# A change to a kernel

A Trainium2 kernel in raw Bass. Each change is traced through the code before it is run; then its result is given, and at the end why.

## The inputs

From the reference program:

~~~python
D_MODEL = 1024
BATCH = 1
SEQ = 1024
DEPTH = 1
N_ATTN_HEADS = 8
HEAD_DIM = 64
ATTN_WIDTH = N_ATTN_HEADS * HEAD_DIM
CONV_GROUPS = 8
CONV_WIDTH = 512
CONV_K = 3
D_FF = 4 * D_MODEL
PLE_DIM = 256
Q_BLOCK = 128
EPS = 1e-6
SPLIT_SIZES = (ATTN_WIDTH, ATTN_WIDTH, ATTN_WIDTH, CONV_WIDTH, CONV_WIDTH, CONV_WIDTH, D_MODEL, D_MODEL)
SPLIT_POINTS = tuple(int(v) for v in np.cumsum(SPLIT_SIZES)[:-1])
D_IN = sum(SPLIT_SIZES)
DEPTH_2 = 2
N_MEM = 256
BLOCK_Q = 128
MIX_WIDTH = D_MODEL
MEM_WIDTH = D_MODEL // 4
MAIN_WIDTH = MIX_WIDTH - MEM_WIDTH
MEM_HEADS = 4
MEM_DIM = MEM_WIDTH // MEM_HEADS
MLA_V = 64
MLA_HEADS = MAIN_WIDTH // MLA_V
MLA_NOPE = 64
MLA_ROPE = 32
MLA_QK = MLA_NOPE + MLA_ROPE
Q_LORA = 384
KV_LORA = 256
ROPE_THETA = 10000.0
MAX_POS_OFFSET = 4096
FOX_DIM = 64
FOX_HEADS = MAIN_WIDTH // FOX_DIM
N_A = (DEPTH_2 + 1) // 2
N_B = DEPTH_2 // 2
A_IN = Q_LORA + KV_LORA + MLA_ROPE + MEM_WIDTH + MIX_WIDTH
_drawn_inputs = setup_inputs
def setup_inputs(seed=0):
    out = dict(first_inputs(seed))
    for name, value in second_inputs(seed + 1).items():
        if name != "x":
            out[name + "_2"] = value
    return out
def setup_inputs(seed=0):
    import zlib
    import numpy as np
    out = dict(_drawn_inputs(seed))
    spreads = {}
    factors = {'g_ple': 8.0,
     'norm_pre_2': 5.145,
     'norm_post_2': 7.744,
     'mem_norm_2': 8.0,
     'q_norm_a_2': 8.0,
     'kv_norm_a_2': 8.0}
    for name, (base, spread) in spreads.items():
        noise = np.random.default_rng([zlib.crc32(name.encode()), seed]).standard_normal(out[name].shape)
        drawn = base * np.exp(spread * noise) if base else spread * noise
        out[name] = __import__('jax').numpy.asarray(drawn.astype(out[name].dtype))
    for name, factor in factors.items():
        out[name] = (out[name] * factor).astype(out[name].dtype)
    return out
~~~

## The kernel

This version passes the check below. Parts that the changes do not touch are left out, as marked.

~~~python
from contextlib import ExitStack
import numpy as np
import concourse.bass as bass
from concourse import mybir
F32 = mybir.dt.float32
F32R = mybir.dt.float32r
I32 = mybir.dt.int32
ALU = mybir.AluOpType
ACT = mybir.ActivationFunctionType
AX = mybir.AxisListType
P = 128
S = 1024
D = 1024
KT = D // P
HALF = 512
# ... lines 16 to 21 left out
MLA_HEADS = 12
FOX_PAIRS = 6
# ... lines 24 to 28 left out
UNITS = 27
C_ID, C_ONE, C_TRI, C_REST = 0, 128, 256, 384
C_MASK01, C_CAP, C_NEG = 512, 768, 1024
C_HEAD = 1536
# ... lines 33 to 39 stand in the diff
V_BGA, V_BGC = 85, 93
V_CONV = 101
V_BF = 113
N_VEC = 114
N_SLABS = {"sb": 3 * SB_PAIRS, "conv": 3 * CONV_TILES, "mix": 3 * KT, "wo": KT,
           "mlp": 4 * (FF // FF_CHUNK), "ple": 2 + KT, "mem": 8,
           "a_in": 2 + 3 + 2 + 1, "mla": MLA_HEADS, "a_gate": KT, "a_out": KT,
           "b_in": 3, "fox": 3 * FOX_PAIRS, "b_gate": KT, "b_out": KT}
TOTAL_SLABS = sum(N_SLABS.values())
# ... lines 49 to 55 left out
        before = self.now(what)
# ... lines 57 to 60 left out
def program(nc, wall, vecs, consts, xt, pt, memt, pos, spill_x, spill_o, spill_out, spill_gate, out):
    ctx = ExitStack()
    def sb(name, shape, dt):
        return ctx.enter_context(nc.sbuf_tensor(name, shape, dt))
    def sem(name):
        return ctx.enter_context(nc.semaphore(name))
    con = sb("con", [P, N_CONST], F32)
    vec = sb("vec", [P, N_VEC], F32)
    tri_r = sb("tri_r", [P, P], F32R)
    rest_r = sb("rest_r", [P, P], F32R)
# ... lines 71 to 77 stand in the diff
    wl = sb("wl", [P, 2, KT, P], F32R)
    with nc.sbuf_tensor("xold_t", [P, KT, S], F32) as xold_t, nc.sbuf_tensor("z_t", [P, KT, S], F32) as z_t:
        pass
    with ExitStack() as second:
        qa2_h, qa2_l, ka2_h, ka2_l = (second.enter_context(nc.sbuf_tensor(n, [P, S], F32R))
                                      for n in ("qa2_h", "qa2_l", "ka2_h", "ka2_l"))
        v1_b = second.enter_context(nc.sbuf_tensor("v1_b", [P, 8, P], F32R))
        vl_a, vl_b = (second.enter_context(nc.sbuf_tensor(n, [P, 8, 64], F32R)) for n in ("vl_a", "vl_b"))
        dg = second.enter_context(nc.sbuf_tensor("dg", [P, 2, HALF], F32R))
        inv = [second.enter_context(nc.sbuf_tensor(f"inv{i}", [P, HALF], F32)) for i in range(2)]
# ... lines 88 to 93 left out
    def at(unit, name, shape, dt, extra=0):
        with ExitStack() as s:
            if unit or extra:
                s.enter_context(nc.sbuf_tensor(name + "_below", [P, unit * UNIT // 4 + extra // 4], F32))
# ... lines 98 to 156 left out
    ka_h, ka_l = at(5, "ka_h", [P, S], F32R), at(6, "ka_l", [P, S], F32R)
    kvf = at(7, "kvf", [P, S], F32)
    v1_a = at(15, "v1_a", [P, 8, P], F32R)
    qa, ka = ((qa_h, qa_l), (qa2_h, qa2_l)), ((ka_h, ka_l), (ka2_h, ka2_l))
# ... lines 161 to 164 left out
    trig = at(18, "trig", [P, S], F32)
    qf = at(19, "qf", [P, S], F32)
    ang = [at(22, "ang0", [P, S], F32), at(19, "ang1", [P, S], F32), at(18, "ang2", [P, S], F32)]
    posi = at(15, "posi", [P, S], I32)
    fkb, fkx, fqb, fqx = ([at(u + 4 * i, f"{n}{i}", [P, S], F32R) for i in range(2)]
# ... lines 170 to 174 left out
    fq_base, fdg = at(1, "fq_base", [P, S], F32), at(2, "fdg", [P, 2, HALF], F32R)
    finv = [at(3, f"finv{i}", [P, HALF], F32, 2048 * i) for i in range(2)]
# ... lines 177 to 182 left out
    ps = ctx.enter_context(nc.psum_tensor("ps", [P, 2, S], F32))
    aux = ctx.enter_context(nc.psum_tensor("aux", [P, 2, HALF], F32))
    row = aux[:, :, :].rearrange("p a b -> p (a b)")
    ob = ctx.enter_context(nc.psum_tensor("ob", [P, 2, HALF], F32))
    init_in, p_in, m_in, pos_in, xold_in = map(sem, ("init_in", "p_in", "m_in", "pos_in", "xold_in"))
    x_in = [sem(f"x_in{k}") for k in range(KT)]
    raw_in, out_in = [sem(f"raw_in{i}") for i in range(2)], [sem(f"out_in{i}") for i in range(4)]
    ot_out, spill_done, end_out = map(sem, ("ot_out", "spill_done", "end_out"))
    w_high, w_split, slab_begun, work_done = map(sem, ("w_high", "w_split", "slab_begun", "work_done"))
    work_free = [sem(f"work_free{i}") for i in range(2)]
    act_end, dve_end, act_chain, dve_chain = map(sem, ("act_end", "dve_end", "act_chain", "dve_chain"))
    const_ready, pads_ready, acc_ready = map(sem, ("const_ready", "pads_ready", "acc_ready"))
    high_ready, tile_ready, tile_split = map(sem, ("high_ready", "tile_ready", "tile_split"))
    sq_ready, sq_used, rt_ready, rs_ready = map(sem, ("sq_ready", "sq_used", "rt_ready", "rs_ready"))
    msq_ready, macc_ready, mstat_done = map(sem, ("msq_ready", "macc_ready", "mstat_done"))
    nt_ready, nh_ready, norm_ready = map(sem, ("nt_ready", "nh_ready", "norm_ready"))
    upd_ready, final_ready = map(sem, ("upd_ready", "final_ready"))
    ln_ready, sp_ready, sph_ready, spl_ready = map(sem, ("ln_ready", "sp_ready", "sph_ready", "spl_ready"))
    tri_done, d_ready, pwh_ready, pwl_ready = map(sem, ("tri_done", "d_ready", "pwh_ready", "pwl_ready"))
    av_done, oh_ready, o_ready = map(sem, ("av_done", "oh_ready", "o_ready"))
    abs_ready, ea_ready, pw_ready, rest_done = map(sem, ("abs_ready", "ea_ready", "pw_ready", "rest_done"))
    z_done, z_free, piece_done, piece_free = map(sem, ("z_done", "z_free", "piece_done", "piece_free"))
    op_left, o_in = map(sem, ("op_left", "o_in"))
    nm_ready, pn_ready, pt_done = map(sem, ("nm_ready", "pn_ready", "pt_done"))
    pth_ready, ptl_ready, oa_done, oa_taken = map(sem, ("pth_ready", "ptl_ready", "oa_done", "oa_taken"))
    table_ready, sin_ready, qn_ready, rope_ready = map(sem, ("table_ready", "sin_ready", "qn_ready", "rope_ready"))
# ... lines 209 to 214 stand in the diff
    qh_ready, ql_ready, kvf_ready, kh_ready, kl_ready, vh_ready, vl_ready = \
        map(sem, ("qh_ready", "ql_ready", "kvf_ready", "kh_ready", "kl_ready", "vh_ready", "vl_ready"))
    fpiece_done, fpiece_free = map(sem, ("fpiece_done", "fpiece_free"))
    ms_done, ms_free = map(sem, ("ms_done", "ms_free"))
    fq_ready, fk_ready, fbias_ready, fqx_ready, fkx_ready, fvh_ready, fvl_ready = \
        map(sem, ("fq_ready", "fk_ready", "fbias_ready", "fqx_ready", "fkx_ready", "fvh_ready", "fvl_ready"))
    gate_out, gate_in = [sem(f"gate_out{i}") for i in range(2)], sem("gate_in")
    silu_ready, mem_o_in, g_made = map(sem, ("silu_ready", "mem_o_in", "g_made"))
# ... lines 223 to 228 left out
    SB_UNITS = []
    for pair in range(SB_PAIRS):
# ... lines 231 to 239 left out
        pair, u = divmod(step, NU // SB_PAIRS)
# ... lines 241 to 251 left out
    def a_units(step):
        return [divmod(u, KT) for u in range(A_UNITS * step, A_UNITS * (step + 1))] if step < MEM_STEPS else []
# ... lines 254 to 257 left out
    B_ACT = {1: "shift", 2: "abs", 3: "exp", 4: "ln", 9: "q", 10: "k", 15: "vt", 16: "v"}
    B_DVE_FIRST = {1: "ones", 5: "out q", 7: "ones v", 9: "out k", 10: "bias row low", 11: "key row", 12: "low q", 13: "out v",
                   16: "other key row"}
# ... lines 261 to 267 stand in the diff
    Y_STEPS = {MLA_LAST + i: m for i, m in ((0, 0), (1, 1), (2, 2), (4, 3), (5, 4), (7, 7), (9, 6))}
    G_STEPS = {2 * N_HT * (p + 1) + AV_LAG + 2: p for p in range(MLA_HEADS // 2 - 1)}
# ... lines 270 to 278 stand in the diff
    FOX_PARTS = {a + i: (piece, *ks) for a, piece in ((0, "v"), (9, "q"), (16, "k"))
                 for i, ks in enumerate(((0, 2), (2, 3), (3, 4), (4, 5), (5, 6), (6, 8)))}
    FOX_PARTS[7] = ("vt", 0, 8)
# ... lines 282 to 284 left out
    def fox_step(step, table):
        pair, c = divmod(step + FOX_AHEAD, 2 * N_HT)
        return (table[c], pair + 1) if c in table and pair + 1 < FOX_PAIRS else (None, 0)
# ... lines 288 to 290 left out
        pair, j = divmod(step, 2 * N_HT)
# ... lines 292 to 298 left out
    LO, HI = slice(0, 64), slice(64, P)
    @block.sync
    def _(sp):
        sp.dma_start(con[:], consts).then_inc(init_in, 16)
# ... lines 303 to 319 left out
    def _(pool):
        def split(s, slab_words):
            loaded, begun, high = slab_words
# ... lines 323 to 326 left out
            pool.wait_ge(w_high, high)
# ... lines 328 to 345 left out
    def _(pe):
# ... lines 347 to 359 left out
        def proj(w, sl, ks, rh, rl, n=S, ready=None, read=None):
# ... lines 361 to 374 left out
        def product(ks, rh, rl, n=S, ready=None, sl=None, read=None):
# ... lines 376 to 379 left out
        def two_products(rh, rl, ready, begun=True, between=None, lead=0, order=tuple(range(KT))):
            if not lead:
                slabs, slots = [slab(), slab()], [work()[1], work()[1]]
            else:
                slabs, slots = [slab()], [work()[1]]
# ... lines 385 to 410 left out
        def transposes(src, n, slab_next=False):
# ... lines 412 to 515 left out
        def logits(u):
            pair, chunk, kb, first, n = SB_UNITS[u]
# ... lines 518 to 539 left out
        def av(u):
            pair, chunk, kb, first, n = SB_UNITS[u]
# ... lines 542 to 563 left out
        for step in range(NU + 3):
# ... lines 565 to 597 left out
        norm_row(S, slab_next=True)
# ... lines 599 to 622 left out
        pe.matmul(ob[:, 1, 0:8], zero_r[:, :].bitcast(F32), ones[:, 0:8], start=True, stop=True,
                  skip_group_check=True).then_inc(slab_begun, 1)
# ... lines 625 to 648 left out
        def mem_scores(layer, n, dst):
# ... lines 650 to 652 left out
            for qi in range(2):
                q0 = c * 256 + qi * P
                (qh, ql), (kh, kl) = [q[:, h % 2, q0:q0 + P] for q in pads[h // 2]], (km_h[layer], km_l[layer])
                for j, (l, r) in enumerate(((qh, kh), (qh, kl), (ql, kh))):
                    m = pe.matmul(dst[:, qi * N_MEM:(qi + 1) * N_MEM], l, r[:, h // 2, :], start=(j == 0), stop=(j == 2),
                                  skip_group_check=True)
# ... lines 659 to 735 left out
        tile_sums(2, S, 1, slab_next=True)
# ... lines 737 to 760 left out
        def latent_kv(h):
            pe.wait_ge(qn_ready, h + 1)
            pe.wait_ge(rope_ready, h + 1)
# ... lines 764 to 774 left out
        def softmax(heads, mx, max_operands, max_ready, parts, parts_ready, value_operands, value_ready, dgs):
            T, M, G = t.take("tiles", heads * N_HT), t.take("maxima", 8 * heads), t.take("sums", 2 * heads)
            def maximum(h, i):
                n, keys = 8 * h + i, (i + 1) * P
                if n > 0:
                    pe.wait_ge(mx_free, M + n)
                if i == 0:
                    max_ready(h)
                q, k = max_operands(h)
                for a, b in widths(keys):
                    pe.matmul(ps[:, mx, a:b], q[:, i * P:(i + 1) * P], k[:, a:b], start=True, stop=(b < keys),
                              skip_group_check=True)
                pe.matmul(ps[:, mx, keys - P:keys], id_r[:, :], neg_q, start=False, stop=True,
                          skip_group_check=True).then_inc(mx_done, 1)
            def scores(u):
                h, i = divmod(u, N_HT)
                c, kb, n0 = HEAD_TILES[i]
                if u >= 2:
                    pe.wait_ge(ph_ready, T + u - 1)
# ... lines 794 to 809 stand in the diff
                g, last = 2 * h + c, kb == 4 * c + 3
                if i == 0:
                    value_ready(h)
                if kb == 0 and g >= 2:
                    pe.wait_ge(ot_made, G + g - 1)
                pe.wait_ge(ph_ready, T + u + 1)
                ph, pl = px_h[u % 4][:, n0:HALF], px_l[u % 4][:, n0:HALF]
                v_ones, v_low = value_operands(h, kb)
                pe.matmul(ob[:, g % 2, n0:HALF], v_ones, ph, start=(kb == 0), stop=False, skip_group_check=True)
                pe.matmul(ob[0:64, g % 2, n0:HALF], v_low, ph, start=False, stop=False, skip_group_check=True)
# ... lines 820 to 835 stand in the diff
                for j, (lw, r) in enumerate(((wh, hh), (wh, hl), (wl, hh))):
                    for a in (0, HALF):
                        m = pe.matmul(ps[:, slot, a:a + HALF], lw[:, sl, k, :], r[:, k, a:a + HALF],
# ... lines 839 to 851 left out
        last_gate(sl, slot, range(5))
        latent_kv(0)
        t.fresh = True
# ... lines 855 to 870 stand in the diff
                    latent_kv(h + 1)
                elif i == 6:
# ... lines 873 to 878 stand in the diff
            if a == 0:
                if number > 0:
                    pe.wait_ge(fpiece_free, number)
# ... lines 882 to 901 left out
        heads = 2 * FOX_PAIRS
        def fox_max_ready(h):
            pe.wait_ge(fq_ready, h + 1)
            pe.wait_ge(fk_ready, h + 1)
            pe.wait_ge(fbias_ready, h + 1)
# ... lines 907 to 913 stand in the diff
        for step in range(-FOX_AHEAD, heads * N_HT + AV_LAG):
            if step == AV_LAG:
# ... lines 916 to 930 stand in the diff
    vcol = lambda c, rows=slice(0, P): vec[rows, c:c + 1]
    ccol = lambda c, rows=slice(0, P): con[rows, c:c + 1]
    @block.scalar
    def _(act):
# ... lines 935 to 943 left out
        def chain(ins):
            ins.then_inc(act_chain, 1)
            act.wait_ge(act_chain, t.next(act_chain))
        def copy(out_, in_, scale=1.0):
            return act.activation(out_, in_, ACT.Copy, scale=scale)
        def take_out(dst, func=ACT.Copy, n=S, **kw):
            w, slot = work()
            act.activation(dst, ps[:, slot, 0:n], func, **kw).then_inc(work_free[slot], 1)
            return w
        def square(src, n=S):
# ... lines 954 to 956 left out
            act.activation(sq[i % 2][:, 0:n], src, ACT.Square).then_inc(sq_ready, 1)
        def roots(n, d, bank=0, late=0):
            act.wait_ge(sq_used, t.now(sq_used) - late)
            act.activation(rt[bank][:, 0:n // P], ob[:, bank, 0:n // P], ACT.Sqrt, bias=ccol(C_EPS), scale=1.0 / d).then_inc(rt_ready, 1)
        def norm_stats(src, ktiles, n, d, ready=None):
# ... lines 962 to 966 left out
        def take_out_with_square(dst):
            w, slot = work()
            square(ps[:, slot, :])
            copy(dst, ps[:, slot, :]).then_inc(work_free[slot], 1)
        def norm_tiles(ktiles, n, dst, between=None, tmp=nt):
            for k in range(ktiles):
                act.wait_ge(nt_ready, t.next(nt_ready))
                copy(dst[:, k, :], tmp[k % 2][:, 0:n]).then_inc(nh_ready, 1)
# ... lines 975 to 979 left out
        def q_pair(q):
            w, slot = work()
            copy(q[LO, 0, :], ps[LO, slot, :], SCALE_64)
            copy(q[HI, 1, :], ps[HI, slot, :], SCALE_64).then_inc(high_ready, 1)
# ... lines 984 to 987 left out
        def sb_take(piece, pair, slot, free):
            if piece == "q":
                q = pads[pair % 2][0]
                copy(q[LO, 0, :], ps[LO, slot, :], SCALE_64)
                copy(q[HI, 1, :], ps[HI, slot, :], SCALE_64).then_inc(high_ready, 1)
            elif piece == "k":
                copy(ks[pair % 2][0][:, :], ps[:, slot, :]).then_inc(high_ready, 1)
# ... lines 995 to 1001 left out
        for step in range(NU + 4):
# ... lines 1003 to 1046 left out
            piece, _, tiles, pair, number = sb_piece(step)
# ... lines 1048 to 1200 left out
        def memory_attention(layer, src, ot, extra):
# ... lines 1202 to 1207 left out
            for step in range(MEM_STEPS + 1):
# ... lines 1209 to 1217 left out
                if step > 0:
# ... lines 1219 to 1221 left out
                    if c == 0 and h == 2:
                        act.wait_ge(ot_out, t.now(ot_out))
                    copy(ot[(LO, HI)[h % 2], c * 256:(c + 1) * 256], ob[0:64, o % 2, 0:256]).then_inc(oa_taken, 1)
                    if c == 3 and h % 2 == 1:
                        act.wait_ge(oa_taken, t.now("oa"))
                        act.dma_start(spill_out[MAIN_TILES + h // 2], ot[:, :]).then_inc(ot_out, 16)
# ... lines 1228 to 1249 left out
        def gates_of_b():
            barrier(act, t, act_end)
            act.wait_ge(ot_out, t.now(ot_out))
# ... lines 1253 to 1257 left out
            for m in range(KT):
# ... lines 1259 to 1262 left out
                copy(y_h[:, m, :], gt_late[m % 2][:, :]).then_inc(high_ready, 1)
# ... lines 1264 to 1273 left out
        act.dma_start(posi[HI, :], pos.partition_broadcast(64)).then_inc(pos_in, 16)
# ... lines 1275 to 1280 left out
        act.activation(trig[HI, :], ang[1][HI, :], ACT.Sin).then_inc(sin_ready, 1)
        roots(S, 384, 0, late=1)
        square(ckv_t[:, 1, :])
        act.wait_ge(ot_out, 32)
        act.wait_ge(gate_out[0], 16 * 3)
# ... lines 1286 to 1293 stand in the diff
            act.wait_ge(q_done, h + 1)
            if h > 0:
                act.wait_ge(ql_ready, h)
            copy(qf[LO, :], ps[LO, LATENT, :], SCALE_MLA).then_inc(qn_ready, 1)
# ... lines 1298 to 1304 stand in the diff
                act.wait_ge(kl_ready, h)
            copy(kvf[:, :], ps[:, LATENT, :]).then_inc(kvf_ready, 1)
        def latent_k_high(h):
            act.wait_ge(kvf_ready, h + 1)
            copy(ka[h % 2][0][LO, :], kvf[LO, :]).then_inc(kh_ready, 1)
        def latent_v_high(h):
# ... lines 1311 to 1323 stand in the diff
                h, i = divmod(u, N_HT)
                g = 2 * h + HEAD_TILES[i][0]
                return g, sums[g % 2][(LO, HI)[h % 2], :]
            def exponential(u):
                n0 = HEAD_TILES[u % N_HT][2]
                act.wait_ge(st_done, T + u + 1)
                if u >= 4:
                    act.wait_ge(pl_ready, T + u - 3)
                act.activation(px[u % 4][:, n0:HALF], aux[:, u % 2, n0:HALF], ACT.Exp).then_inc(ex_ready, 1)
            def high_part(u):
                n0 = HEAD_TILES[u % N_HT][2]
                if u >= 4:
                    act.wait_ge(at_done, T + u - 3)
                act.activation(px_h[u % 4][:, n0:HALF], aux[:, u % 2, n0:HALF], ACT.Exp).then_inc(ph_ready, 1)
            def log_sum(u):
                g, dst = of_chunk(u)
                act.wait_ge(at_done, T + u + 1)
                if g >= 2:
                    act.wait_ge(ot_made, G + g - 1)
                act.activation(dst, ob[HI, g % 2, :], ACT.Ln).then_inc(ls_ready, 1)
            def inverse_sum(u):
# ... lines 1345 to 1350 stand in the diff
                    exponential(step)
                if last_of_chunk(done, heads):
# ... lines 1353 to 1361 stand in the diff
                sent = step - AV_LAG - 3
                if last_of_chunk(sent, heads) and sent % (2 * N_HT) == 2 * N_HT - 1:
                    pair = sent // (2 * N_HT)
                    act.wait_ge(ot_made, G + 4 * pair + 4)
                    act.dma_start(spill_out[pair], ot[:, :]).then_inc(ot_out, 16)
                    t.take(ot_out, 16)
# ... lines 1368 to 1372 left out
        latent_kv(0)
        latent_k_high(0)
        latent_v_high(0)
        evacuated(w7)
# ... lines 1377 to 1387 stand in the diff
                copy(ka2_h[HI, :], ka_h[HI, :].bitcast(F32))
            if step >= 0 and h + 1 < MLA_HEADS and i in parts:
                parts[i](h + 1)
# ... lines 1391 to 1401 left out
        last.then_inc(high_ready, 1)
# ... lines 1403 to 1409 left out
        act.preload_act_table_set("natural_log_exp_and_others")
        def fox_out(piece, pair):
            act.wait_ge(fpiece_done, fox_number(piece, pair) + 1)
# ... lines 1413 to 1419 stand in the diff
            act.wait_ge(fpiece_free, fox_number("vt" if what == "v" else what, pair) + 1)
            if what == "v":
                if h >= 2:
                    act.wait_ge(at_done, fox_base + N_HT * (h - 1))
                copy(fv1[h % 2][:, :, 0:64], fvr[pair % 2][:, :, h % 2 * 64:h % 2 * 64 + 64]).then_inc(fvh_ready, 1)
                return
            if h >= 2:
                act.wait_ge(st_done, fox_base + N_HT * (h - 1))
            if what == "q":
                copy(fqb[h % 2][rows, :], fqr[rows, :]).then_inc(fq_ready, 1)
            else:
                copy(fkb[h % 2][rows, :], fkr[rows, :]).then_inc(fk_ready, 1)
# ... lines 1432 to 1451 left out
        for step in range(-FOX_AHEAD, 2 * FOX_PAIRS * N_HT + AV_LAG + 5):
# ... lines 1453 to 1463 left out
    def _(dve):
# ... lines 1465 to 1476 left out
        def chain(ins):
            dve.wait_ge(dve_chain, link(ins))
        def low(dst, src, hi):
            return dve.tensor_tensor(dst, src, hi.bitcast(F32), ALU.subtract)
        def low_out(dst, hi, slot_src, slot):
            dve.wait_ge(high_ready, t.next(high_ready))
# ... lines 1483 to 1487 left out
        def square_adder(ktiles, late=1, last=None):
            first = t.take("sq", ktiles)
            total = acc if ktiles == KT else cq_acc
            def add(k):
                if k == 1:
# ... lines 1493 to 1495 left out
                    dve.tensor_tensor(total[:, :], sq[first % 2][:, :], sq[(first + 1) % 2][:, :], ALU.add).then_inc(sq_used, 2)
                elif 1 < k < ktiles - late:
                    dve.wait_ge(sq_ready, first + k + 1)
                    dve.wait_ge(sq_used, first + k)
                    dve.tensor_tensor(total[:, :], total[:, :], sq[(first + k) % 2][:, :],
                                      ALU.add).then_inc(last if last is not None and k == ktiles - 1 else sq_used, 1)
            return add
        def add_squares(ktiles):
            add = square_adder(ktiles)
            for k in range(1, ktiles - 1):
                add(k)
        def norm_tiles(src, ktiles, n, gain, hi, lo, between=None, tmp=nt):
            base = t.take(norm_ready, ktiles)
            for k in range(ktiles + 1):
# ... lines 1510 to 1514 left out
                if k > 0:
                    dve.wait_ge(nh_ready, t.next(nh_ready))
                    low(lo[:, k - 1, :], tmp[(k - 1) % 2][:, 0:n], hi[:, k - 1, :]).then_inc(norm_ready, 1)
                    if between:
                        between(k - 1)
        def norm(src, ktiles, n, gain, hi, lo, bank=0):
            norm_row(n, bank)
            norm_tiles(src, ktiles, n, gain, hi, lo)
        def update(ysrc, xsrc, dst, gain, ready=upd_ready, low_part=None, squares=None):
# ... lines 1524 to 1527 left out
            def added(k, linked):
                dve.wait_ge(dve_chain, linked)
                dve.tensor_tensor(dst[:, k, :], xsrc[:, k, :], ysrc[:, k, :], ALU.add).then_inc(ready, 1)
# ... lines 1531 to 1543 left out
        def q_pair(q_high, q_low):
            w, slot = work()
            dve.wait_ge(high_ready, t.next(high_ready))
            for h, rows in ((0, LO), (1, HI)):
                i = dve.scalar_tensor_tensor(out=q_low[rows, h, :], in0=ps[rows, slot, :], scalar=SCALE_64,
                                             in1=q_high[rows, h, :].bitcast(F32), op0=ALU.mult, op1=ALU.subtract)
            i.then_inc(work_free[slot], 1)
        dve.wait_ge(init_in, 32)
        for dst, c in ((tri_r, C_TRI), (rest_r, C_REST), (id_r, C_ID)):
# ... lines 1553 to 1559 stand in the diff
        norm(x_t, KT, S, V_PRE, hh, hl)
        def sb_take(piece, pair, slot, free):
            if piece == "v":
                return
            dve.wait_ge(high_ready, t.next(high_ready))
            if piece == "q":
                q_high, q_low = pads[pair % 2]
                for h, rows in ((0, LO), (1, HI)):
                    i = dve.scalar_tensor_tensor(out=q_low[rows, h, :], in0=ps[rows, slot, :], scalar=SCALE_64,
                                                 in1=q_high[rows, h, :].bitcast(F32), op0=ALU.mult, op1=ALU.subtract)
                i.then_inc(free, 1)
            elif piece == "k":
                low(ks[pair % 2][1][:, :], ps[:, slot, :], ks[pair % 2][0][:, :]).then_inc(free, 1)
# ... lines 1573 to 1578 left out
        for step in range(NU + 4):
            a, m, b = step, step - 1, step - 2
            if 0 <= b < NU:
                pair, chunk, kb, first, n = SB_UNITS[b]
# ... lines 1583 to 1591 left out
            if 0 <= m < NU:
                n = SB_UNITS[m][4]
                dve.wait_ge(sph_ready, m + 1)
                low(sp_l[m % 3][:, :, 0:n], eb[m % 3][:, :, 0:n], sp_h[m % 2][:, :, 0:n]).then_inc(spl_ready, 1)
            if a < NU:
                pair, chunk, kb, first, n = SB_UNITS[a]
# ... lines 1598 to 1613 left out
            if 0 <= b < NU:
                n = SB_UNITS[b][4]
                dve.wait_ge(pwh_ready, b + 1)
                low(pw_l[b % 3][:, :, 0:n], zb[b % 3][:, :, 0:n], pw_h[:, :, 0:n]).then_inc(pwl_ready, 1)
# ... lines 1618 to 1624 left out
            piece, _, tiles, pair, number = sb_piece(step)
# ... lines 1626 to 1829 left out
        def gates_of_b():
            barrier(dve, t, dve_end)
            tiles = 2 * KT
            for m in range(KT):
# ... lines 1834 to 1841 left out
                dve.wait_ge(high_ready, t.next(high_ready))
                low(y_l[:, m, :], g, y_h[:, m, :]).then_inc(tile_split, 1)
# ... lines 1844 to 1877 left out
        chain(dve.tensor_scalar(a1, a1, ccol(C_SHIFT, HI), None, ALU.add))
# ... lines 1879 to 1881 left out
        chain(dve.tensor_tensor(ps[HI, slot, :], ps[HI, slot, :], a_row[HI, :], ALU.mult))
        dve.wait_ge(sin_ready, t.next(sin_ready))
        chain(dve.tensor_scalar(trig[96:P, :], trig[96:P, :], ccol(C_SIGN, slice(96, P)), None, ALU.mult))
        rope(slot, qf).then_inc(work_free[slot], 1)
# ... lines 1886 to 1904 stand in the diff
        def latent_v_low(h):
            dve.wait_ge(vh_ready, h + 1)
# ... lines 1907 to 1913 stand in the diff
                dve.wait_ge(mx_done, M + n + 1)
                if n >= 4:
                    dve.wait_ge(dg_ready, M + n - 3)
                dve.tensor_reduce(nm[:, n % 4:n % 4 + 1], ps[:, mx, 0:(i + 1) * P], AX.X, ALU.max, negate=True).then_inc(mx_free, 1)
            def low_part(u):
                n0 = HEAD_TILES[u % N_HT][2]
                dve.wait_ge(ph_ready, T + u + 1)
                if u >= 4:
# ... lines 1922 to 1930 stand in the diff
                u = step - AV_LAG - 1
                if not last_of_chunk(u, heads):
                    return
                h, i = divmod(u, N_HT)
                c = HEAD_TILES[i][0]
                g, rows = 2 * h + c, (LO, HI)[h % 2]
                dve.wait_ge(inv_ready, G + g + 1)
                if g % 4 == 0:
                    ot_free(g // 4)
                dve.tensor_tensor(ot[rows, c * HALF:(c + 1) * HALF], ob[0:64, g % 2, :], sums[g % 2][rows, :],
                                  ALU.mult).then_inc(ot_made, 1)
            return tile, weighted
# ... lines 1943 to 1948 left out
        def gated(m):
            if m < MAIN_TILES:
                dve.wait_ge(ot_made, 4 * m + 4)
# ... lines 1952 to 1958 left out
        def y_low(m):
            dve.wait_ge(high_ready, t.next(high_ready))
            low(y_l[:, m, :], gate_t[:, m, :], y_h[:, m, :]).then_inc(tile_split, 1)
# ... lines 1962 to 1969 stand in the diff
                dve.tensor_copy(ka2_l[HI, :], ka_l[HI, :].bitcast(F32))
            if step == 1:
                dve.memset(v1[1][:, :, 64:P].bitcast(F32), 1.0)
            if step >= 0 and h + 1 < MLA_HEADS and i in parts:
                parts[i](h + 1)
            weighted(step)
            if step in G_STEPS:
# ... lines 1977 to 1984 left out
        dve.wait_ge(high_ready, t.next(high_ready))
# ... lines 1986 to 1996 left out
        def forget(what):
# ... lines 1998 to 2017 left out
            elif what == "key row":
                key_row(fkb[0], HI)
# ... lines 2020 to 2023 left out
            else:
                move, piece = what.split()
                if move == "out":
# ... lines 2027 to 2033 stand in the diff
            if what == "bias":
                if h >= 2:
                    dve.wait_ge(st_done, fox_base + N_HT * (h - 1))
                dve.tensor_scalar(fqb[h % 2][other, :], fq_base[other, :], ccol(C_HEAD + h, other), None,
                                  ALU.mult).then_inc(fbias_ready, 1)
            elif what == "q":
                dve.wait_ge(fq_ready, h + 1)
                dve.tensor_copy(fqx[h % 2][rows, :], fqb[h % 2][rows, :].bitcast(F32))
                low(fqx[h % 2][other, :], fqr[rows, :], fqb[h % 2][rows, :]).then_inc(fqx_ready, 1)
            elif what == "k":
                dve.wait_ge(fk_ready, h + 1)
                dve.tensor_copy(fkx[h % 2][other, :], fkb[h % 2][rows, :].bitcast(F32))
                low(fkx[h % 2][rows, :], fkr[rows, :], fkb[h % 2][rows, :]).then_inc(fkx_ready, 1)
# ... lines 2047 to 2050 left out
        def fox_out(piece, pair, by_row=f_row):
# ... lines 2052 to 2056 left out
            else:
                if piece == "k":
                    dve.wait_ge(fkx_ready, 2 * pair)
                dst = fkr if piece == "k" else fvt
# ... lines 2061 to 2066 left out
        for step in range(-FOX_AHEAD, 2 * FOX_PAIRS * N_HT + AV_LAG + 2):
# ... lines 2068 to 2084 left out
def tiles_of(w):
    k, m = w.shape[0] // P, w.shape[1] // P
    return w.reshape(k, P, m, P).transpose(2, 1, 0, 3)
def padded(w, cols):
    full = np.zeros((w.shape[0], P), np.float32)
    for at, a, b in cols:
        full[:, at:at + b - a] = w[:, a:b]
    return full
def weight_stream(w_in, w_attn_out, w_conv_out, w_o, w_up, w_down, w_ple_gate, w_ple_proj, w_mem_kv,
                  w_out, w_in_a, w_q_up_a, w_kv_up_a, w_in_b):
    slabs = []
    win = tiles_of(w_in)
    for pair in range(SB_PAIRS):
# ... lines 2098 to 2119 left out
    slabs += list(tiles_of(padded(w_in_a, [(64, 640, 672), (96, 656, 672), (112, 640, 656)])))
    gates_late = list(tiles_of(w_in_a[:, 1696:1952]))
    slabs.append(gates_late[0])
    for h in range(MLA_HEADS):
        q = tiles_of(padded(w_q_up_a, [(0, 96 * h, 96 * h + 96), (96, 96 * h + 80, 96 * h + 96), (112, 96 * h + 64, 96 * h + 80)]))[0]
        kv = tiles_of(w_kv_up_a[:, P * h:P * (h + 1)])[0]
        slabs.append(np.concatenate([q, kv, np.zeros((P, 3, P), np.float32)], 1))
        if h == 0:
# ... lines 2128 to 2134 stand in the diff
    slabs += list(tiles_of(w_in_b[:, 2572:3596])) + list(tiles_of(w_out[1]))
    assert len(slabs) == TOTAL_SLABS
    return np.ascontiguousarray(np.stack(slabs))
def vectors(gains, b_gate, w_conv, b_f):
    v = np.zeros((P, N_VEC), np.float32)
    for at, g in gains:
# ... lines 2141 to 2148 stand in the diff
    i = np.arange(P)
    before = i[:, None] < i[None, :]
    c[:, C_ID:C_ID + P] = np.eye(P)
    c[:, C_ONE:C_ONE + P] = 1.0
    c[:, C_TRI:C_TRI + P] = ~before
    c[:, C_REST:C_REST + P] = before
    c[:, C_MASK01 + P:C_MASK01 + 256] = before
    c[:, C_CAP:C_CAP + P] = NEG
    c[:, C_CAP + P:C_CAP + 256] = np.where(before, -NEG, NEG)
# ... lines 2158 to 2166 stand in the diff
    inv = (np.float32(10000.0) ** (-np.arange(half, dtype=np.float32) / half)).astype(np.float32)
    c[64:, C_INV] = np.tile(inv, 4)
    c[64:96, C_OFF], c[64:96, C_SHIFT] = 0.25, np.pi / 2
# ... lines 2170 to 2200 left out
~~~

## The check

Each version is built for the chip and then run in the instruction-level simulator with its race detector on. The run must end, and the outputs must be finite and agree with the reference within bounds. A version can fail by a data race, a semaphore race, a deadlock, NaN or inf, wrong values, a read of memory that it has not written, or a refusal by the build. The simulator fills memory that was never written with NaN and refuses most reads of bytes that still belong to an earlier tile.

## Change 1, to the kernel above

~~~diff
--- before.py
+++ after.py
@@ -33,7 +33,8 @@
 C_INV, C_OFF, C_SIGN, C_SHIFT = 1548, 1549, 1550, 1551
 C_EPS = 1552
 C_QH, C_QL, C_QONE, C_KH, C_KL, C_KONE = 1553, 1554, 1555, 1556, 1557, 1558
-N_CONST = 1560
+C_FIRST = 1560
+N_CONST = 1592
 V_PRE, V_POST, V_MLP, V_POSTMLP, V_PLE = 0, 8, 16, 24, 32
 V_PRE2, V_POST2, V_MEM = 40, 56, 72
 V_QN, V_KVN = 80, 83
@@ -71,7 +72,7 @@
     id_r = sb("id_r", [P, P], F32R)
     neg_r = sb("neg_r", [P, 2, 256], F32R)
     zero_r = sb("zero_r", [P, P], F32R)
-    ones_r = sb("ones_r", [P, P], F32R)
+    first_r = sb("first_r", [P, 32], F32R)
     neg_flat = neg_r[:, :, :].rearrange("p a b -> p (a b)")
     raw = sb("raw", [P, 2, KT, P], F32)
     wh = sb("wh", [P, 2, KT, P], F32R)
@@ -209,6 +210,7 @@
     rope_made = sem("rope_made")
     row_done, ple_ready, gate_tile = map(sem, ("row_done", "ple_ready", "gate_tile"))
     mx_done, mx_free, dg_ready = map(sem, ("mx_done", "mx_free", "dg_ready"))
+    mrow_done, mrow_ready = map(sem, ("mrow_done", "mrow_ready"))
     st_done, ex_ready, ph_ready, pl_ready, at_done = map(sem, ("st_done", "ex_ready", "ph_ready", "pl_ready", "at_done"))
     ls_ready, inv_ready, ot_made = map(sem, ("ls_ready", "inv_ready", "ot_made"))
     q_done, kv_done, vt_done = map(sem, ("q_done", "kv_done", "vt_done"))
@@ -261,7 +263,7 @@
     B_DVE_LAST = {5: "log", 6: "scan", 7: "high", 8: "low", 9: "bias row", 10: "key base", 11: "bias", 13: "low k"}
     HEAD_TILES = [(c, kb, max(kb * P - c * HALF, 0)) for c in range(2) for kb in range(4 * c + 4)]
     N_HT = len(HEAD_TILES)
-    AV_LAG, MLA_LEAD, FOX_LEAD = 2, 5, 5
+    AV_LAG, LEAD = 2, 5
     LATENT, MLA_MAX, FOX_MAX = 0, 1, 0
     MLA_LAST = (MLA_HEADS - 1) * N_HT
     A_ORDER = (0, 1, 2, 3, 4, 7, 6, 5)
@@ -270,9 +272,18 @@
     G_STEPS.update({MLA_LAST - 2: 7, MLA_LAST - 1: 6})
     G_ORDER = (0, 1, 2, 3, 4, 7, 6, 5)
     FETCH_STEP = MLA_LAST - N_HT + 6
-    def maximum_of(step, lead, heads):
-        h, i = divmod(step + lead, N_HT)
-        return (h, i) if i < 8 and h < heads else (None, None)
+    MAX_AHEAD = {-5: (0, 1), -4: (2,), -3: (3,), -2: (4,), -1: (5,), 0: (6,), 1: (7,)}
+    ROW_AHEAD = {-2: 0, 2: 1}
+    def of_head(step, table, heads, nothing):
+        for h in (max(step, 0) // N_HT, step // N_HT + 1):
+            if h < heads and step - h * N_HT in table:
+                return h, table[step - h * N_HT]
+        return None, nothing
+    def maxima_of(step, heads):
+        h, blocks = of_head(step, MAX_AHEAD, heads, ())
+        return [(h, i) for i in blocks]
+    def row_of(step, heads):
+        return of_head(step, ROW_AHEAD, heads, 0)
     def last_of_chunk(u, heads):
         return 0 <= u < heads * N_HT and HEAD_TILES[u % N_HT][1] == 4 * HEAD_TILES[u % N_HT][0] + 3
     FOX_AHEAD = 5
@@ -794,16 +805,21 @@
                 if i == 0:
                     parts_ready(h)
                 if kb == 0:
-                    pe.wait_ge(dg_ready, M + 8 * h + 4 * c + 4)
+                    pe.wait_ge(mrow_ready, G + 2 * h + c + 1)
                 st = aux[:, u % 2, n0:HALF]
                 for j, (k, q) in enumerate(parts(h)):
-                    pe.matmul(st, k[:, kb * P:(kb + 1) * P], q[:, c * HALF + n0:(c + 1) * HALF],
-                              start=(j == 0), stop=False, skip_group_check=True)
-                m = pe.matmul(st, ones_r[:, :], dgs[:, c, n0:HALF], start=False, stop=(kb < 4 * c), skip_group_check=True)
+                    m = pe.matmul(st, k[:, kb * P:(kb + 1) * P], q[:, c * HALF + n0:(c + 1) * HALF],
+                                  start=(j == 0), stop=(kb < 4 * c and j == len(parts(h)) - 1), skip_group_check=True)
                 if kb >= 4 * c:
                     m = pe.matmul(aux[:, u % 2, n0:n0 + P], neg_q, id_r[:, :], start=False, stop=True,
                                   skip_group_check=True)
                 m.then_inc(st_done, 1)
+            def maxima_row(h, c):
+                pe.wait_ge(dg_ready, M + 8 * h + 4 * c + 4)
+                if c == 0 and h > 0:
+                    pe.wait_ge(ot_made, G + 2 * h - 1)
+                dst = ob[0:32, 0, :] if c == 0 else ps[0:32, mx, HALF:S]
+                pe.matmul(dst, first_r[:, :], dgs[:, c, :], start=True, stop=True, skip_group_check=True).then_inc(mrow_done, 1)
             def values(u):
                 h, i = divmod(u, N_HT)
                 c, kb, n0 = HEAD_TILES[i]
@@ -820,16 +836,17 @@
                 pe.wait_ge(pl_ready, T + u + 1)
                 pe.matmul(ob[:, g % 2, n0:HALF], v_ones, pl, start=False, stop=last,
                           skip_group_check=True).then_inc(at_done, 1)
-            return maximum, scores, values
+            return maximum, maxima_row, scores, values
         def latent_max_ready(h):
             pe.wait_ge(qh_ready, h + 1)
             pe.wait_ge(kh_ready, h + 1)
         def latent_parts_ready(h):
             pe.wait_ge(ql_ready, h + 1)
             pe.wait_ge(kl_ready, h + 1)
-        maximum, scores, values = softmax(
-            MLA_HEADS, MLA_MAX, lambda h: (qa[h % 2][0], ka[h % 2][0]), latent_max_ready,
-            lambda h: [(ka[h % 2][a], qa[h % 2][b]) for a, b in ((0, 0), (0, 1), (1, 0))], latent_parts_ready,
+        maximum, maxima_row, scores, values = softmax(
+            MLA_HEADS, MLA_MAX, lambda h: (qa[h % 2][0][0:96, :], ka[h % 2][0][0:96, :]), latent_max_ready,
+            lambda h: [(ka[h % 2][a][0:rows, :], qa[h % 2][b][0:rows, :]) for a, b, rows in ((0, 0, P), (0, 1, 96), (1, 0, 96))],
+            latent_parts_ready,
             lambda h, kb: (v1[h % 2][:, kb, :], vl[h % 2][:, kb, :]), lambda h: pe.wait_ge(vl_ready, h + 1), dg)
         def last_gate(sl, slot, ks):
             for k in ks:
@@ -855,16 +872,13 @@
         last_gate(sl, slot, range(5, KT)).then_inc(work_done, 1)
         latent_vt(0)
         evacuated(w7)
-        for step in range(-MLA_LEAD, 0):
-            maximum(*maximum_of(step, MLA_LEAD, MLA_HEADS))
-        for step in range(MLA_HEADS * N_HT + AV_LAG):
+        for step in range(-LEAD, MLA_HEADS * N_HT + AV_LAG):
             h, i = divmod(step, N_HT)
-            if h < MLA_HEADS:
+            if 0 <= h < MLA_HEADS:
                 scores(step)
-            mh, mi = maximum_of(step, MLA_LEAD, MLA_HEADS)
-            if mh is not None:
-                maximum(mh, mi)
-            if h + 1 < MLA_HEADS:
+            for block_of in maxima_of(step, MLA_HEADS):
+                maximum(*block_of)
+            if 0 <= h and h + 1 < MLA_HEADS:
                 if i < 3:
                     latent_q(h + 1, i)
                 elif i == 4:
@@ -873,6 +887,9 @@
                     latent_vt(h + 1)
             if step >= AV_LAG:
                 values(step - AV_LAG)
+            rh, rc = row_of(step, MLA_HEADS)
+            if rh is not None:
+                maxima_row(rh, rc)
         output(True)
         def fox_part(piece, a, b, pair):
             number = fox_number(piece, pair)
@@ -907,7 +924,7 @@
         def fox_parts_ready(h):
             pe.wait_ge(fqx_ready, h + 1)
             pe.wait_ge(fkx_ready, h + 1)
-        maximum, scores, values = softmax(
+        maximum, maxima_row, scores, values = softmax(
             heads, FOX_MAX, lambda h: (fqb[h % 2], fkb[h % 2]), fox_max_ready,
             lambda h: [(fkb[h % 2], fqb[h % 2]), (fkx[h % 2], fqx[h % 2])], fox_parts_ready,
             lambda h, kb: (fv1[h % 2][:, kb, :], fvl[:, h % 2, kb, :]), lambda h: pe.wait_ge(fvl_ready, h + 1), fdg)
@@ -916,15 +933,16 @@
                 pe.wait_ge(oa_taken, t.now("oa"))
             if 0 <= step < heads * N_HT:
                 scores(step)
-            if step >= -FOX_LEAD:
-                mh, mi = maximum_of(step, FOX_LEAD, heads)
-                if mh is not None:
-                    maximum(mh, mi)
+            for block_of in maxima_of(step, heads):
+                maximum(*block_of)
             part, pair = fox_step(step, FOX_PARTS)
             if part:
                 fox_part(*part, pair)
             if step >= AV_LAG:
                 values(step - AV_LAG)
+            rh, rc = row_of(step, heads)
+            if rh is not None:
+                maxima_row(rh, rc)
         gates()
         output(False)
         assert t.now("slab") == TOTAL_SLABS, (t.now("slab"), TOTAL_SLABS)
@@ -1286,8 +1304,7 @@
         norm_tiles(3, S, cq_h)
         w6, w7 = t.take("work"), t.take("work")
         act.wait_ge(rope_made, 1)
-        copy(ka_h[64:96, :], qf[64:96, :])
-        copy(ka_h[96:P, :], qf[64:96, :]).then_inc(high_ready, 1)
+        copy(ka_h[64:96, :], qf[64:96, :]).then_inc(high_ready, 1)
         roots(S, 256, 1)
         norm_tiles(2, S, ckv_h)
         def latent_q_nope(h):
@@ -1298,7 +1315,7 @@
         def latent_q_high(h):
             act.wait_ge(qn_ready, h + 1)
             act.wait_ge(rope_ready, h + 1)
-            copy(qa[h % 2][0][:, :], qf[:, :]).then_inc(qh_ready, 1)
+            copy(qa[h % 2][0][0:96, :], qf[0:96, :]).then_inc(qh_ready, 1)
         def latent_kv(h):
             act.wait_ge(kv_done, h + 1)
             if h > 0:
@@ -1311,13 +1328,13 @@
             act.wait_ge(vt_done, h + 1)
             copy(v1[h % 2][:, :, 0:64], ps[:, LATENT, :].rearrange("p (k f) -> p k f", k=8)[:, :, 64:P]).then_inc(vh_ready, 1)
         parts = {2: latent_q_nope, 3: latent_q_high, 4: latent_kv, 5: latent_k_high, 6: latent_v_high}
-        def softmax(heads, lead, dgs, sums):
+        def softmax(heads, mx, dgs, sums, row_dst):
             T, M, G = t.take("tiles", heads * N_HT), t.take("maxima", 8 * heads), t.take("sums", 2 * heads)
             def diagonal(h, i):
                 n = 8 * h + i
                 act.wait_ge(mx_free, M + n + 1)
                 if i % 4 == 0 and h > 0:
-                    act.wait_ge(st_done, T + N_HT * h - (8 if i == 0 else 0))
+                    act.wait_ge(mrow_done, G + 2 * h - 1 + i // 4)
                 act.activation(dgs[:, i // 4, i % 4 * P:(i % 4 + 1) * P], ident, ACT.Identity,
                                scale=nm[:, n % 4:n % 4 + 1]).then_inc(dg_ready, 1)
             def of_chunk(u):
@@ -1345,6 +1362,10 @@
                 g, dst = of_chunk(u)
                 act.wait_ge(ls_ready, G + g + 1)
                 act.activation(dst, dst, ACT.Exp, scale=-1.0).then_inc(inv_ready, 1)
+            def maxima_row(h, c):
+                act.wait_ge(mrow_done, G + 2 * h + c + 1)
+                src = ob[0:32, 0, :] if c == 0 else ps[0:32, mx, HALF:S]
+                copy(row_dst(h)[:, c * HALF:(c + 1) * HALF], src).then_inc(mrow_ready, 1)
             def tile(step):
                 done = step - AV_LAG - 1
                 if 0 <= step < heads * N_HT:
@@ -1353,9 +1374,11 @@
                     log_sum(done)
                 if 0 <= step < heads * N_HT:
                     high_part(step)
-                mh, mi = maximum_of(step, lead, heads) if step >= -lead else (None, None)
-                if mh is not None:
-                    diagonal(mh, mi)
+                rh, rc = row_of(step, heads)
+                if rh is not None:
+                    maxima_row(rh, rc)
+                for block_of in maxima_of(step, heads):
+                    diagonal(*block_of)
                 if last_of_chunk(done, heads):
                     inverse_sum(done)
             def send(step):
@@ -1377,11 +1400,11 @@
         gates_from_dram()
         gate_with_silu(7, w7, gate_t[:, 7, :])
         act.preload_act_table_set("natural_log_exp_and_others")
-        tile, _ = softmax(MLA_HEADS, MLA_LEAD, dg, inv)
+        tile, _ = softmax(MLA_HEADS, MLA_MAX, dg, inv, lambda h: qa[h % 2][0][96:P, :])
         def y_high(m):
             act.wait_ge(g_made, G_ORDER.index(m) + 1)
             copy(y_h[:, m, :], gate_t[:, m, :]).then_inc(high_ready, 1)
-        for step in range(-MLA_LEAD, MLA_HEADS * N_HT + AV_LAG + 5):
+        for step in range(-LEAD, MLA_HEADS * N_HT + AV_LAG + 5):
             h, i = divmod(step, N_HT)
             tile(step)
             if step == 0:
@@ -1413,7 +1436,10 @@
             if pair >= 2:
                 act.wait_ge(fvl_ready, 2 * pair - 2)
             copy(fvr[pair % 2][:, :, :], ps[:, FOX_SLOT, :].rearrange("p (k f) -> p k f", k=8)).then_inc(fpiece_free, 1)
-        fox_tile, fox_send = softmax(2 * FOX_PAIRS, FOX_LEAD, fdg, finv)
+        def fox_row(h):
+            a = 64 * (1 - h % 2) + 32 * (1 - h // 6)
+            return fqb[h % 2][a:a + 32, :]
+        fox_tile, fox_send = softmax(2 * FOX_PAIRS, FOX_MAX, fdg, finv, fox_row)
         fox_base = t.now("tiles") - 2 * FOX_PAIRS * N_HT
         def fox_high(what, h):
             pair, rows = h // 2, (LO, HI)[h % 2]
@@ -1553,7 +1579,7 @@
             dve.tensor_copy(dst[:, :], con[:, c:c + P])
         dve.tensor_copy(neg_flat, con[:, C_NEG:C_NEG + 512])
         dve.memset(zero_r[:, :].bitcast(F32), 0.0)
-        dve.memset(ones_r[:, :].bitcast(F32), 1.0).then_inc(const_ready, 1)
+        dve.tensor_copy(first_r[:, :], con[:, C_FIRST:C_FIRST + 32]).then_inc(const_ready, 1)
         add = square_adder(KT, 0, acc_ready)
         for k in range(1, KT):
             add(k)
@@ -1886,19 +1912,20 @@
         evacuated(w)
         dve.tensor_scalar(trig[HI, :], trig[HI, :], SCALE_MLA, None, ALU.mult).then_inc(rope_made, 1)
         norm(cq_t, 3, S, V_QN, cq_h, cq_l)
+        dve.memset(ka_h[96:P, :].bitcast(F32), 1.0)
         gate_scaled(6, gt_late)
         norm(ckv_t, 2, S, V_KVN, ckv_h, ckv_l, 1)
         def rope_low(high, rest):
             dve.wait_ge(high_ready, t.next(high_ready))
-            low(rest[64:96, :], qf[64:96, :], high[64:96, :])
-            return low(rest[96:P, :], qf[64:96, :], high[64:96, :])
+            return low(rest[64:96, :], qf[64:96, :], high[64:96, :])
         chain(rope_low(ka_h, ka_l))
         def latent_rope(h):
             dve.wait_ge(q_done, h + 1)
-            dve.tensor_tensor(qf[HI, :], ps[HI, LATENT, :], trig[HI, :], ALU.mult).then_inc(rope_ready, 1)
+            chain(dve.tensor_tensor(qf[HI, :], ps[HI, LATENT, :], trig[HI, :], ALU.mult))
+            dve.tensor_tensor(qf[64:96, :], qf[64:96, :], qf[96:P, :], ALU.add).then_inc(rope_ready, 1)
         def latent_q_low(h):
             dve.wait_ge(qh_ready, h + 1)
-            low(qa[h % 2][1][:, :], qf[:, :], qa[h % 2][0][:, :]).then_inc(ql_ready, 1)
+            low(qa[h % 2][1][0:96, :], qf[0:96, :], qa[h % 2][0][0:96, :]).then_inc(ql_ready, 1)
         def latent_k_low(h):
             dve.wait_ge(kh_ready, h + 1)
             low(ka[h % 2][1][LO, :], kvf[LO, :], ka[h % 2][0][LO, :]).then_inc(kl_ready, 1)
@@ -1907,7 +1934,7 @@
             low(vl[h % 2][:, :, :], ps[:, LATENT, :].rearrange("p (k f) -> p k f", k=8)[:, :, 64:P],
                 v1[h % 2][:, :, 0:64]).then_inc(vl_ready, 1)
         parts = {2: latent_rope, 4: latent_q_low, 6: latent_k_low, 7: latent_v_low}
-        def softmax(heads, lead, mx, sums, ot_free):
+        def softmax(heads, mx, sums, ot_free):
             T, M, G = t.take("tiles", heads * N_HT), t.take("maxima", 8 * heads), t.take("sums", 2 * heads)
             def maximum(h, i):
                 n = 8 * h + i
@@ -1922,9 +1949,8 @@
                     dve.wait_ge(at_done, T + u - 3)
                 low(px_l[u % 4][:, n0:HALF], px[u % 4][:, n0:HALF], px_h[u % 4][:, n0:HALF]).then_inc(pl_ready, 1)
             def tile(step):
-                mh, mi = maximum_of(step, lead, heads) if step >= -lead else (None, None)
-                if mh is not None:
-                    maximum(mh, mi)
+                for block_of in maxima_of(step, heads):
+                    maximum(*block_of)
                 if 0 <= step < heads * N_HT:
                     low_part(step)
             def weighted(step):
@@ -1962,8 +1988,8 @@
         def ot_read(pair):
             if pair > 0:
                 dve.wait_ge(g_made, pair)
-        tile, weighted = softmax(MLA_HEADS, MLA_LEAD, MLA_MAX, inv, ot_read)
-        for step in range(-MLA_LEAD, MLA_HEADS * N_HT + AV_LAG + 2):
+        tile, weighted = softmax(MLA_HEADS, MLA_MAX, inv, ot_read)
+        for step in range(-LEAD, MLA_HEADS * N_HT + AV_LAG + 2):
             h, i = divmod(step, N_HT)
             tile(step)
             if step == 0:
@@ -2027,7 +2053,7 @@
                     fox_out(piece, 0, b_row)
                 else:
                     fox_low(piece, 0)
-        fox_tile, fox_weighted = softmax(2 * FOX_PAIRS, FOX_LEAD, FOX_MAX, finv, lambda pair: dve.wait_ge(ot_out, 64 + 16 * pair))
+        fox_tile, fox_weighted = softmax(2 * FOX_PAIRS, FOX_MAX, finv, lambda pair: dve.wait_ge(ot_out, 64 + 16 * pair))
         fox_base = t.now("tiles") - 2 * FOX_PAIRS * N_HT
         def fox_low(what, h):
             pair, rows, other = h // 2, (LO, HI)[h % 2], (HI, LO)[h % 2]
@@ -2128,7 +2154,7 @@
             slabs.append(gates_late[1])
     slabs += list(tiles_of(w_out[0]))
     slabs += list(tiles_of(w_in_b[:, 2316:2572]))
-    slabs += list(tiles_of(padded(w_in_b, [(16 * q, 2304, 2316) for q in range(8)])))
+    slabs += list(tiles_of(padded(w_in_b, [(8 * q, 2304 + 6 * (q // 4 % 2), 2310 + 6 * (q // 4 % 2)) for q in range(16)])))
     qkv = tiles_of(w_in_b[:, 0:2304])
     for pair in range(FOX_PAIRS):
         slabs += [qkv[6 * i + pair] for i in ((2, 0, 1) if pair else (0, 1, 2))]
@@ -2141,8 +2167,8 @@
         v[:, at:at + g.size // P] = g.reshape(-1, P).T
     v[:, V_BGA:V_BGA + 16] = b_gate.reshape(16, P).T
     v[:, V_CONV:V_CONV + 12] = w_conv.reshape(12, P).T
-    for q in range(8):
-        v[16 * q:16 * q + MLA_HEADS, V_BF] = b_f
+    for q in range(16):
+        v[8 * q:8 * q + 6, V_BF] = b_f[6 * (q // 4 % 2):6 * (q // 4 % 2) + 6]
     return v
 def constants():
     c = np.zeros((P, N_CONST), np.float32)
@@ -2158,9 +2184,10 @@
     key = np.arange(256)
     for qi in range(2):
         c[:, C_NEG + 256 * qi:C_NEG + 256 * (qi + 1)] = np.where(key[None, :] <= i[:, None] + P * qi, 0.0, NEG)
+    c[:, C_FIRST] = 1.0
+    kind = i % 32 // 8
     for h in range(12):
-        c[h::16, C_HEAD + h] = 1.0
-    kind = i // 16 % 4
+        c[(i % 64 // 32 == h // 6) & (i % 8 == h % 6), C_HEAD + h] = 1.0
     c[:, C_QH], c[:, C_QL], c[:, C_QONE] = kind == 0, kind == 1, -1.0 * (kind >= 2)
     c[:, C_KONE], c[:, C_KH], c[:, C_KL] = kind <= 1, kind == 2, kind == 3
     half = 16
~~~

### Trace

1. The hunks in order.
- Constants: C_FIRST=1560, N_CONST 1560→1592.
- `ones_r` [P,128] becomes `first_r` [P,32].
- New semaphores are `mrow_done` and `mrow_ready`.
- The two leads become LEAD=5 with tables MAX_AHEAD and ROW_AHEAD.
- PE: scores drop the ones×dg matmul and wait on `mrow_ready`. `maxima_row` writes `ob[0:32,0,:]` or `ps[0:32,mx,512:1024]`. MLA operands are cut to 96 rows except the high×high pair. Both PE loops are reordered.
- ACT: `ka_h` gets 64:96 only and `qa` high gets 0:96. The diagonal waits change, and `maxima_row` copies into `qa` rows 96:128 or 32 rows of `fqb`.
- DVE: `first_r` is copied, `ka_h[96:P]` is set to 1.0, `ka_l[96:P]` is no longer written, and `latent_rope` gains an in-place add. The softmax signatures change.
- Host: the forget-gate columns, bias, C_HEAD and `kind` are re-laid in groups of 8 rows.

2. Schedule tables. At step -5, `of_head` gives h=0 and blocks (0,1). At step 7, head 0 lacks 7, while head 1 gives -5. Step 12 gives head 1 block 6's entry 0. Step 139 would be head 12, rejected by `h < heads`. Rows fall at steps 12h-2 and 12h+2. Each head gets eight blocks and two rows, so the counters hold.

3. Could the row waits form a cycle? At step -2 PE issues block 4, then waits for `dg_ready` M+4. ACT made diagonals 0 to 3 in steps -5 to -3, so that passes. ACT then waits for `mrow_done` G+1, which PE has just issued. At step 12h+2 PE runs values(12h), needing `ph_ready` and `pl_ready` for that tile besides `value_ready(h)` and, for h > 0, `ot_made` G+2h-1, then the row, needing `dg_ready` 8h+8 from step 12h+1. ACT's log_sum there needs at_done 12h, met at PE step 12h+1. At step 12h+4 scores wait for `mrow_ready` 2h+2, raised two steps before. No cycle appears.

4. Bank `ob` 0. For h=1 the row at step 10 waits for `ot_made` G+1, meaning chunk g=0 was read by ACT (Ln) and DVE. Values of g=2 write at step 14, after scores(12) waited for `mrow_ready` G+3, so ACT's row read is finished. Head 11 repeats this with 21 and 23. In Fox the old guard `pe.wait_ge(oa_taken, t.now("oa"))` stands at step 2, later than the first row at -2. Does that leave the memory-attention reads open? `dg_ready` comes from ACT diagonals; the Trainium skill's PSUM page calls ScalarE's queue strict FIFO, and the kernel itself covers an earlier copy by a later increment in `sb_take`. The placement of the layer's memory call is left out; nothing printed opens this.

5. Bank of `ps[:,mx,512:]`. The row at 12h+2 follows dg 8h+8, hence the DVE read of block 7. The next write above column 512 is block 4 of head h+1, after `mrow_ready` was waited for. Closed by `pe.wait_ge(mrow_ready, G + 2 * h + c + 1)`.

6. `dg` reuse: for h=1, i=0 waits for G+1 (row 0 of head 0), and i=4 waits for G+2. Both are right.

7. Values. `first_r` has ones in column 0 only, so row 0 of the product is the negated maximum and rows 1 to 31 are zero. In MLA the key side is 1.0 at 96:128. In Fox, h=0 gives a=96 while its bias occupies rows 64:96 (`i % 64 // 32 == h // 6`); row 96 has kind 0, whose C_KONE is 1. For h=7, a=0 and the bias lies in 32:64. The `padded` columns and V_BF agree: q=4 holds forget heads 6 to 11. Row 0 is written to query columns 0:512, while blocks 4 to 7 read columns 512 onward. `fqb` is rewritten for h+2 only after st_done of head h. The arithmetic is sound.

8. `dve.memset(ka_h[96:P, :].bitcast(F32), 1.0)` precedes the ckv norm. ACT's `copy(ka2_h[HI, :], ka_h[HI, :]...)` runs later, behind that norm's handshakes.

9. What reads `ka_l[96:P]`? `rope_low` now writes only `rest[64:96, :]`, and `latent_k_low` writes LO. Yet `dve.tensor_copy(ka2_l[HI, :], ka_l[HI, :].bitcast(F32))` still reads 64:128. Partitions 96:128 of unit 6 therefore have no printed writer under that name. The matmuls use `ka` low at 0:96, so the copied bytes never reach an output. Whether the check objects depends on earlier contents of unit 6, which are left out. This is a second suspicion, reached at run time.

10. New operands in `latent_rope`. The first instruction has `ps` and `trig`, one PSUM and one SBUF input, then a chain wait. The second is `dve.tensor_tensor(qf[64:96, :], qf[64:96, :], qf[96:P, :], ALU.add)`: both inputs lie in SBUF, starting at partitions 64 and 96, thus quadrants 2 and 3. The Trainium skill's VectorE page says that the compiler back end compares the start partitions of a `tensor_tensor`'s SBUF inputs and refuses the instruction (NCC_IBIR297) when they differ. Does printed code already mix them? `low(rest[96:P, :], qf[64:96, :], high[64:96, :])` keeps both inputs at 64, with only the output moved. `low(fqx[other], fqr[rows], fqb[rows])` also matches, and the `ot` product takes `ob` from PSUM. The body of `rope` is left out. On the printed lines the add breaks the rule. The chain wait orders its data but does not change its operands.

11. Remaining places. `maxima_row` has K=128, M=32, N=512, one bank per output, and `first_r` plus `dg` are both F32R. ACT's copy from partitions 0:32 to 96:128 has one input. SBUF shrinks by 512-128-128=256 bytes per partition. Whether some left-out line still names `ones_r` is unseen.

12. Weighing. The mixed-start add would be met at the build, before any run, and on every schedule. The `ka2_l` read follows only in simulation and is harmless to values. The synchronisation and arithmetic close. The forecast is a refusal by the build, with doubt because `rope`'s body is unseen.

Verdict before the run: the build refuses it (chance of passing: 42 in 100).

### Result

The version read memory that it had not written, or went out of bounds.

~~~text
RuntimeError: Attempt to read data for sbuf tensor ka_l (id: 234) accessed memory that's potentially conflicting with
  - ckv_t (line 99, 
~~~

## Trying a fix

Step 9 found this fault. The message's `ka_l` is the source of the copy into `ka2_l[HI, :]`, and `ckv_t` still owns bytes there; the text is cut after `line 99,`. Copying partitions 64:96 alone supplies what the 96-row operands read.

~~~diff
--- before.py
+++ after.py
@@ -1994,5 +1994,5 @@
             tile(step)
             if step == 0:
-                dve.tensor_copy(ka2_l[HI, :], ka_l[HI, :].bitcast(F32))
+                dve.tensor_copy(ka2_l[64:96, :], ka_l[64:96, :].bitcast(F32))
             if step == 1:
                 dve.memset(v1[1][:, :, 64:P].bitcast(F32), 1.0)
~~~

`rope_low` writes exactly the 32 partitions now copied, and `latent_k_low` fills 0:64, so every row of the low key operand has a writer. The high copy may keep `HI`, because the memset fills `ka_h[96:P]`. No count or space total changes. The simulated run got past the first in-place add of step 10, so a refusal there looks unlikely. Later Fox steps may still hide a race or a wrong value. Chance of passing: 77 in 100.

The patched version passed the check.

The run confirms that narrowing the copy clears the refused read and that nothing it hid fails the check; the patched version was not run on a chip. The patch cures the fault and gives up no part of the change. The printed lines show no other copy to mend. The forecast's "got past the first in-place add of step 10" rests on a left-out call of `latent_rope` for head 0, so it was a likely reading.

## Why change 1 failed

The rule comes from the check: most reads of bytes that still belong to an earlier tile are refused. Before the change, `return low(rest[96:P, :], qf[64:96, :], high[64:96, :])` wrote the upper rows before the step-0 copy read them, and that line protected the copy. No matmul needs those rows in the low part: its pair has 96 rows, and only pair (0, 0), both high parts, has 128. By the code, the stale copy would not alter a chip's result.

The trace in hindsight. Step 9 found the read and the missing writer, then deferred it: "Whether the check objects depends on earlier contents of unit 6, which are left out." Bytes never written hold NaN, and most reads of bytes of an earlier tile are refused. The overlaid `at(...)` units make the second plausible, which was reason enough to rank this read first.

Step 10 reported the rule behind NCC_IBIR297 rightly; step 12 assumed that the check's build enforces it, in "The mixed-start add would be met at the build". The patched version keeps `dve.tensor_tensor(qf[64:96, :], qf[64:96, :], qf[96:P, :], ALU.add)` and passes. The Trainium skill's VectorE page says that the compiler back end refuses differing start partitions; the outcome shows only that this check's build did not refuse the add. What a chip does with it was not run.

Step 12 therefore ranked the wrong fault first. The waits of steps 3, 5 and 6 hold on recount, as does the 256-byte saving in step 11.

To carry over. When a change stops writing some partitions of an overlaid buffer, find every remaining reader of them, plain copies included, and treat a read without a fresh writer as a failure of this check even if the copied values are never used.
